# A change to a kernel

A Trainium2 kernel in Tile. Each change is traced through the code before it is run; then its result is given, and at the end why.

## The inputs

From the reference program:

~~~python
D_MODEL = 1024
BATCH = 1
SEQ = 512
DEPTH = 1
CHUNK = 64
EPS = 1e-6
RWKV_HEAD = 64
RWKV_HEADS = 8
RWKV_WIDTH = RWKV_HEADS * RWKV_HEAD
DECAY_LORA = 64
ICLR_LORA = 64
GATE_LORA = 128
GN_EPS = 64e-5
MLSTM_HEADS = 4
MLSTM_DK = 64
MLSTM_DV = 128
MLSTM_QK = MLSTM_HEADS * MLSTM_DK
MLSTM_WIDTH = MLSTM_HEADS * MLSTM_DV
CONV_WIDTH = 4
GATE_SOFTCAP = 15.0
MIX_WIDTH = RWKV_WIDTH + MLSTM_WIDTH
RWKV_COLS = 3 * RWKV_WIDTH + DECAY_LORA + ICLR_LORA + GATE_LORA
MLSTM_COLS = 2 * MLSTM_QK + 2 * MLSTM_WIDTH + 2 * MLSTM_HEADS
IN_COLS = RWKV_COLS + MLSTM_COLS
N_GROUPS = 4
EXPERTS_PER_GROUP = 8
N_EXPERTS = N_GROUPS * EXPERTS_PER_GROUP
TOP_K = 2
D_EXPERT = 256
D_CONV = D_MODEL
CONV_WIDTH_2 = 31
SSM_EXPAND = 2
D_INNER = SSM_EXPAND * D_MODEL
HEAD_DIM = 64
N_SSM_HEADS = D_INNER // HEAD_DIM
D_STATE = 128
SSM_CONV_WIDTH = 4
D_XBC = D_INNER + 2 * N_GROUPS * D_STATE
D_FF = ((8 * D_MODEL // 3 + 255) // 256) * 256
NORM_EPS = 1e-6
LN_EPS = 1e-5
def setup_inputs(seed=0):
    out = dict(first_inputs(seed))
    for name, value in second_inputs(seed + 1).items():
        if name != "x":
            out[name + "_2"] = value
    return out
def setup_inputs(seed=0):
    import zlib
    import numpy as np
    out = dict(_drawn_inputs(seed))
    spreads = {}
    factors = {'ada_b': 4.462,
     'mix_norm_w': 7.935,
     'rwkv_w_up': 22.04,
     'rwkv_k_k': 200.0,
     'rwkv_k_a': 4.494,
     'rwkv_gn_w': 64.0,
     'rwkv_gn_b': 200.0,
     'mlstm_conv_b': 200.0,
     'mlstm_i_b': 64.0,
     'mlstm_hn_w': 64.0,
     'ffn_norm_w': 31.816,
     'moe_b_group': 64.0,
     'moe_b_router': 64.0,
     'b_ada_mix_2': 5.571,
     'conv_dw_b_2': 8.0,
     'conv_ln_w_2': 3.976,
     'conv_ln_b_2': 35.732,
     'ssm_conv_b_2': 8.0,
     'd_skip_2': 8.0,
     'ssm_norm_w_2': 3.068,
     'b_ada_ffn_2': 4.781,
     'rwkv_w0': 8.0,
     'mlstm_conv_w': 8.0,
     'mlstm_f_b': 8.0}
    for name, (base, spread) in spreads.items():
        noise = np.random.default_rng([zlib.crc32(name.encode()), seed]).standard_normal(out[name].shape)
        drawn = base * np.exp(spread * noise) if base else spread * noise
        out[name] = __import__('jax').numpy.asarray(drawn.astype(out[name].dtype))
    for name, factor in factors.items():
        out[name] = (out[name] * factor).astype(out[name].dtype)
    return out
~~~

## The kernel

This version passes the check below. Parts that the changes do not touch are left out, as marked.

~~~python
import math
from contextlib import ExitStack, contextmanager
import concourse.bass as bass
import concourse.tile as tile
from concourse import mybir
from concourse._compat import with_exitstack
F32 = mybir.dt.float32
F32R = mybir.dt.float32r
I32 = mybir.dt.int32
AF = mybir.ActivationFunctionType
ALU = mybir.AluOpType
AX = mybir.AxisListType
PSUM = bass.MemoryType.PSUM
DRAM = bass.MemoryType.DRAM
NK = 8
NT = 4
DECAY = math.exp(-0.5)
class Kern:
    def __init__(self, ctx, tc, a):
        self.ctx, self.tc, self.nc, self.a = ctx, tc, tc.nc, a
        self.pc = self.pg = ctx.enter_context(tc.tile_pool(name="const", bufs=1))
        self.pw = ctx.enter_context(tc.tile_pool(name="weights", bufs=1))
        self.pb = None
        self.nb = {}
        self.ps = ctx.enter_context(tc.tile_pool(name="psum", bufs=1, space=PSUM))
        self.pd = ctx.enter_context(tc.tile_pool(name="dram", bufs=1, space=DRAM))
        self.cols, self.rows = {}, {}
        self.bg, self.credit = {}, {}
        self.uid = 0
        self.consts()
    @contextmanager
    def stage(self, name, **nb):
        with self.tc.tile_pool(name=name, bufs=1, reuse_waits="tile") as pool:
            self.pb = self.pc = pool
            self.nb = nb
            yield
    LATER = (600, 0)
    @contextmanager
    def right(self, name):
        with self.tc.tile_pool(name=name, bufs=1, side="right", reuse_waits="tile") as pool:
            yield pool
    def later(self, gen, q=0):
        self.bg.setdefault(q, []).append(gen)
    def pump(self, n=1, q=0):
        self.credit[q] = self.credit.get(q, 0) + n
        gens = self.bg.get(q, [])
        while self.credit[q] >= 1:
            if not gens:
                self.credit[q] = 0
                break
            try:
                with self.tc.high_priority(offset=-self.LATER[q]):
                    next(gens[0])
                self.credit[q] -= 1
            except StopIteration:
                gens.pop(0)
    def drain(self, q=0):
        while self.bg.get(q):
            self.pump(1, q)
    def u(self, shape=(128, 512), dt=F32, name="u"):
        return self.pb.tile(list(shape), dt, name=name, tag="u2", bufs=self.nb["u2"])
    def v4(self, shape, dt=F32, name="v"):
        return self.pb.tile(list(shape), dt, name=name, tag="v4", bufs=self.nb["v4"])
    def half(self, shape, dt=F32, name="half"):
        return self.pr.tile(list(shape), dt, name=name, tag="h8", bufs=1)
    def r(self, shape, dt=F32, name="r", bufs=1):
        return self.pb.tile(list(shape), dt, name=name, tag="r_" + name, bufs=bufs)
    def big(self, shape=(128, 8, 512), dt=F32, name="big"):
        return self.pg.tile(list(shape), dt, name=name, tag="big", bufs=2)
    def keep(self, shape, dt=F32, name="keep"):
        self.uid += 1
        return self.pg.tile(list(shape), dt, name="%s_%d" % (name, self.uid))
    def mm(self, shape=(128, 512), name="mm"):
        return self.ps.tile(list(shape), F32, name=name, tag="mm", bufs=3)
    def pt(self, shape=(128, 512), name="pt"):
        return self.ps.tile(list(shape), F32, name=name, tag="pt", bufs=5)
    def spill(self, t):
        d = self.pd.tile([128, 512], F32, name="spill%d" % self.uid)
        self.uid += 1
        self.nc.gpsimd.dma_start(d, t)
        return d
    def fetch(self, d):
        t = self.u(name="fetch")
        self.nc.gpsimd.dma_start(t, d)
        return t
    def consts(self):
        nc, pc = self.nc, self.pc
        g = nc.gpsimd
        self.ones = pc.tile([128, 128], F32, name="ones")
        g.memset(self.ones, 1.0)
        self.ident = pc.tile([128, 128], F32, name="ident")
        g.affine_select(self.ident, self.ones, pattern=[[1, 128]], base=0, channel_multiplier=-1,
                        compare_op=ALU.is_equal, fill=0.0)
        self.eps = pc.tile([128, 1], F32, name="eps")
        g.memset(self.eps, 1e-6)
        self.mhalf = pc.tile([128, 16], F32, name="mhalf")
        g.memset(self.mhalf, -0.5)
    def sheet(self, items, pool, q=None):
        nc = self.nc
        cur, at, groups = None, 0, []
        for name, ap in items:
            r, done = ap.shape[0], 0
            while done < r:
                if cur is None or at == 128 or (done == 0 and r <= 128 < at + r):
                    cur = self.u([128, 128], name="sheet")
                    groups.append([cur, 0, []])
# ... lines 107 to 113 left out
        for t, rows, parts in groups:
# ... lines 115 to 117 left out
            c = pool.tile([128, rows], F32, name="cols%d" % self.uid)
            nc.vector.tensor_copy(c, p[:, :rows])
            for name, d0, a0, n, r in parts:
                for i in range(n):
                    self.cols[name, d0 + i] = c[:, a0 + i:a0 + i + 1]
                if n == r:
                    self.cols[name] = c[:, a0:a0 + n]
    DEEP = dict(wraw=8, whi=5, wlo=5)
    def wblock(self, w, n0, width, k0=0, nk=NK, deep=False):
        nc = self.nc
        m = nk * width
        if deep:
            get = lambda t, dt: self.pm.tile([128, 1024], dt, name="m" + t, tag="m" + t, bufs=self.DEEP[t])
        else:
            get = lambda t, dt: self.pw.tile([128, 1024], dt, name=t, tag=t, bufs=3 if t == "wraw" else 2)
        raw, hi, lo = get("wraw", F32), get("whi", F32R), get("wlo", F32R)
        r3, h3, l3 = (t[:, :m].rearrange("p (k n) -> p k n", n=width) for t in (raw, hi, lo))
        src = w[k0 * 128:(k0 + nk) * 128, n0:n0 + width].rearrange("(k p) n -> p k n", p=128)
        nc.sync.dma_start(r3, src)
        nc.scalar.activation(hi[:, :m], raw[:, :m], AF.Copy)
        nc.vector.tensor_tensor(lo[:, :m], raw[:, :m], hi[:, :m].bitcast(F32), op=ALU.subtract)
        return h3, l3
    def wraw(self, src, nk):
        raw = self.pw.tile([128, 1024], F32, name="wraw", tag="wraw", bufs=3)
        r = raw.rearrange("p (k n) -> p k n", k=nk)
        self.nc.sync.dma_start(r, src)
        return r
    def split(self, hi, lo, src):
        self.nc.scalar.activation(hi, src, AF.Copy)
        self.nc.vector.tensor_tensor(lo, src, hi.bitcast(F32), op=ALU.subtract)
    def mm3(self, out, lh, ll, rh, rl, start=True, stop=True):
        t = self.nc.tensor
        t.matmul(out, lh, rh, start=start, stop=False)
        t.matmul(out, lh, rl, start=False, stop=False)
        t.matmul(out, ll, rh, start=False, stop=stop)
    def proj_f(self, out, w, m0, mw, x, nk=NK):
        for k in range(nk):
            self.mm3(out, w[0][:, k, m0:m0 + mw], w[1][:, k, m0:m0 + mw], x[0][:, k], x[1][:, k],
                     start=(k == 0), stop=(k == nk - 1))
    def silu_c(self, name):
        t = self.keep([128, 8], name="silu")
        self.nc.scalar.activation(t, self.cols[name], AF.Silu)
        return t
    def ada_acc(self, cs, w, n0, width=1024):
        nc = self.nc
        V = nc.vector
        acc = self.v4([128, 1024], name="acc") if width == 1024 else self.u(name="acc")
        nq = 1024 // width
        for q0 in range(0, 8, nq):
            raw = self.v4([128, nq, width], name="araw")
            nc.sync.dma_start(raw, w[q0 * 128:(q0 + nq) * 128, n0:n0 + width].rearrange("(q p) n -> p q n", p=128))
            for i in range(nq):
                q = q0 + i
                if q == 0:
                    V.tensor_scalar(acc, raw[:, i], cs[:, 0:1], None, op0=ALU.mult)
                else:
                    V.scalar_tensor_tensor(acc, raw[:, i], cs[:, q:q + 1], acc, op0=ALU.mult, op1=ALU.add)
            yield acc
    def ada_cols(self, cs, w, n0, bias, name, scale_by=None, part=None):
        nc = self.nc
        if part:
            k0, kn, c = 4, 4, self.cols[name]
        else:
            k0, kn = 0, 8 if part is None else 4
            c = self.cols[name] = self.keep([128, 8], name="ada")
        for acc in self.ada_acc(cs, w, n0 + k0 * 128, kn * 128):
            yield
        p = self.pt([128, 8], name="adap")
        for j in range(kn):
            nc.tensor.matmul(p[:, j:j + 1], acc[:, j * 128:(j + 1) * 128], self.ones[:, 0:1], start=True, stop=True)
        s = slice(k0, k0 + kn)
        nc.vector.tensor_tensor(c[:, s], p[:, 0:kn], bias[:, s], op=ALU.add)
        if scale_by is not None:
            nc.vector.scalar_tensor_tensor(c[:, s], c[:, s], 1.0, scale_by[:, s], op0=ALU.add, op1=ALU.mult)
        yield
    def ada_row(self, cs, w, n0, b, name, scale_by=None):
        nc = self.nc
        for acc in self.ada_acc(cs, w, n0):
            yield
        dst = self.pd.tile([1, 1024], F32, name="row_" + name)
        for h in range(2):
            s = slice(h * 512, (h + 1) * 512)
            r = self.u([1, 512], name="arow")
            br = self.u([1, 512], name="brow")
            nc.sync.dma_start(br, b[:, s])
            p = self.pt([1, 512], name="rowp")
            nc.tensor.matmul(p, self.ones[:, 0:1], acc[:, s], start=True, stop=True)
            nc.vector.tensor_tensor(r, p, br, op=ALU.add)
            if scale_by is not None:
                sr = self.u([1, 512], name="srow")
                nc.sync.dma_start(sr, scale_by[:, s])
                nc.vector.scalar_tensor_tensor(r, r, 1.0, sr, op0=ALU.add, op1=ALU.mult)
            nc.gpsimd.dma_start(dst[:, s], r)
        self.rows[name] = dst
        yield
    def row(self, name):
        r = self.v4([128, 1024], name="row")
        self.nc.gpsimd.dma_start(r, self.rows[name].to_broadcast([128, 1024]))
        return r
    def rstd(self, xs):
        nc = self.nc
        st = self.pb.tile([128, 4], F32, name="rstd", tag="stat", bufs=8)
        for j in range(2):
            junk = self.u(name="junk")
            nc.scalar.activation(junk, xs[j], AF.Square, accum_out=st[:, j:j + 1])
        nc.vector.tensor_tensor(st[:, 2:3], st[:, 0:1], st[:, 1:2], op=ALU.add)
        nc.vector.tensor_scalar(st[:, 2:3], st[:, 2:3], 1.0 / 1024, 1e-6, op0=ALU.mult, op1=ALU.add)
        nc.gpsimd.tensor_tensor(st[:, 3:4], st[:, 2:3], self.mhalf[:, 0:1], op=ALU.pow)
        return st[:, 3:4]
    def to_features(self, xs):
        out = []
        for k in range(NK):
            p = self.pt(name="xtp")
            for t in range(NT):
# ... lines 232 to 234 left out
            if k % 2:
                self.nc.vector.tensor_copy(h, p)
            else:
                self.nc.scalar.activation(h, p, AF.Copy)
            out.append(h)
        return out
    def modulate(self, xT, R, scale, shift, keep=False):
        nc = self.nc
        hi, lo = self.big(dt=F32R, name="hhi"), self.big(dt=F32R, name="hlo")
        for k in range(NK):
            src, s, b = xT[k], scale[:, k:k + 1], shift[:, k:k + 1]
            x = self.u(name="xm") if keep else src
            if R is None:
                nc.vector.tensor_scalar(x, src, s, None, op0=ALU.mult)
            else:
                nc.vector.scalar_tensor_tensor(x, src, s, R, op0=ALU.mult, op1=ALU.mult)
            nc.scalar.activation(hi[:, k], x, AF.Identity, bias=b)
            nc.vector.scalar_tensor_tensor(lo[:, k], x, b, hi[:, k].bitcast(F32), op0=ALU.add, op1=ALU.subtract)
        return hi, lo
    def spread(self, col4):
        p = self.pt(name="spread")
        for t in range(NT):
            self.nc.tensor.matmul(p[:, t * 128:(t + 1) * 128], col4[:, t:t + 1].to_broadcast([128, 128]), self.ident,
                                  start=True, stop=True)
        return p
    def residual(self, xsrc, w, y, gate, dst=None, nk=NK, features=True, dstT=None, logits=None, mul=None, back=False):
        nc = self.nc
        Te = nc.tensor
        view = lambda ap, t, c: ap[t * 128:(t + 2) * 128, c:c + 256].rearrange("(t p) c -> p t c", p=128)
        ss = self.keep([128, 6, 4], name="ss")
        pieces, xT = [], []
        for j in range(4):
            c0 = j * 256
            ps = [self.mm([128, 2, 256], name="pres") for _ in range(2)]
            ks = list(range(0, nk, 4))
            for n, k0 in enumerate(reversed(ks) if back else ks):
                kn = min(4, nk - k0)
                hi, lo = self.wblock(w, c0, 256, k0, kn)
                for t in range(NT):
                    s = slice(t * 128, (t + 1) * 128)
                    for k in range(kn):
                        xh, xl = y[0][k0 + k][:, s], y[1][k0 + k][:, s]
                        first = n == 0 and k == 0 and t % 2 == 0
                        last = n == len(ks) - 1 and k == kn - 1
                        o = ps[t // 2][:, t % 2]
                        Te.matmul(o, xh, hi[:, k], start=first, stop=False, skip_group_check=True)
                        Te.matmul(o, xl, hi[:, k], start=False, stop=False, skip_group_check=True)
                        Te.matmul(o, xh, lo[:, k], start=False, stop=last, skip_group_check=True)
                self.pump(2)
            g = gate[:, None, c0:c0 + 256].to_broadcast([128, 2, 256])
            row = []
            for i in range(2):
                x = self.u([128, 2, 256], name="xres")
                nc.sync.dma_start(x, view(xsrc, 2 * i, c0))
                y_ = self.u([128, 2, 256], name="gy")
                nc.vector.tensor_tensor(y_, ps[i], g, op=ALU.mult)
                nc.vector.tensor_tensor(x, x, y_, op=ALU.add)
                for t in range(2):
                    nc.scalar.activation(y_[:, t], x[:, t], AF.Square, accum_out=ss[:, j, 2 * i + t:2 * i + t + 1])
                if dst is not None:
                    nc.gpsimd.dma_start(view(dst, 2 * i, c0), x)
                row.append(x)
            pieces.append(row)
            for k in range(2 * j, 2 * j + 2):
                if not features:
                    break
                p = self.pt(name="xtp")
# ... lines 302 to 305 left out
                if k % 2:
                    nc.vector.tensor_copy(h, p)
                else:
                    nc.scalar.activation(h, p, AF.Copy)
                xT.append(h)
                if dstT is not None:
                    nc.gpsimd.dma_start(dstT[k], h)
                if logits is not None:
                    pl, wl = logits
                    for t in range(NT):
                        Te.matmul(pl[:, t], h[:, t * 128:(t + 1) * 128], wl[:, k], start=(k == 0 and t == 0),
                                  stop=(k == 7), skip_group_check=True)
            if mul is not None:
                for x in row:
                    nc.vector.tensor_tensor(x, x, mul[:, None, c0:c0 + 256].to_broadcast([128, 2, 256]), op=ALU.mult)
        nc.vector.tensor_reduce(ss[:, 4], ss[:, 0:4].rearrange("p j t -> p t j"), axis=AX.X, op=ALU.add)
        nc.vector.tensor_scalar(ss[:, 4], ss[:, 4], 1.0 / 1024, 1e-6, op0=ALU.mult, op1=ALU.add)
        nc.gpsimd.tensor_tensor(ss[:, 5], ss[:, 4], self.mhalf[:, 0:4], op=ALU.pow)
        return pieces, ss[:, 5], xT
    def log1pexp(self, out, z, sign):
        V, A = self.nc.vector, self.nc.scalar
        sh = [128, z.shape[1], z.shape[2]]
        t = lambda nm: self.pb.tile(sh, F32, name=nm, tag=nm, bufs=1)
# ... lines 329 to 345 left out
def vec(ap):
    return ap.rearrange("o (r c) -> (o r) c", c=128)
def taps(ap):
    return ap.rearrange("o j (r c) -> (o j r) c", c=128)
class RWKV:
    HEADS = (slice(0, 64), slice(64, 128))
    PACE = 1
    def __init__(self, K, h, w_in):
        self.K, self.h, self.w = K, h, w_in
        nc, pc = K.nc, K.pr
        g = nc.gpsimd
        P = lambda n, w=128: pc.tile([128, w], F32, name=n)
        self.strict, self.incl = P("rw_strict", 64), P("rw_incl", 64)
        for m, op in ((self.strict, ALU.is_gt), (self.incl, ALU.is_ge)):
            g.memset(m, 1.0)
            for q in self.HEADS:
                g.affine_select(m[q], m[q], pattern=[[1, 64]], base=0, channel_multiplier=-1, compare_op=op, fill=0.0)
        self.mhead = P("rw_head")
        g.memset(self.mhead, 0.0)
        for q in self.HEADS:
            g.memset(self.mhead[q, q.start:q.stop], 1.0)
        self.mlow = P("rw_low", 64)
        g.memset(self.mlow, 0.0)
        for q in self.HEADS:
            g.memset(self.mlow[q.start + 32:q.stop, 0:32], 1.0)
        self.mean = P("rw_mean")
        g.tensor_scalar(self.mean, self.mhead, 1.0 / 64, 0.0, op0=ALU.mult, op1=ALU.add)
        self.rst = P("rw_rst", 512)
        g.memset(self.rst, 1.0)
        g.memset(self.rst.rearrange("p (c t) -> p c t", t=64)[:, :, 0:1], 0.0)
        self.om = P("rw_om", 14)
        nc.vector.tensor_scalar(self.om, K.cols["mu"], -1.0, 1.0, op0=ALU.mult, op1=ALU.add)
        self.oka = P("rw_oka", 4)
        nc.vector.tensor_scalar(self.oka, K.cols["k_a"], -1.0, 1.0, op0=ALU.mult, op1=ALU.add)
        self.gneps = P("rw_gneps", 1)
        g.memset(self.gneps, 64e-5)
        self.l8 = P("rw_l8", 1)
        g.memset(self.l8, 8.0 * math.log(2.0))
        self.pcs = pc.tile([128, 4, 8], F32, name="rw_pc")
        self.lora = [K.u(name="lora") for _ in range(2)]
        for j, n in enumerate(("rwkv_w_up", "rwkv_a_up")):
            g.memset(self.lora[j], 0.0)
            nc.sync.dma_start(self.lora[j][j * 64:j * 64 + 64], K.a[n][0])
    def shifted(self, i, name, out=None):
        K, nc = self.K, self.K.nc
# ... lines 391 to 396 left out
        nc.scalar.activation(u, p3, AF.Copy, scale=self.om[:, i:i + 1])
# ... lines 398 to 401 left out
    def project(self):
        K, nc = self.K, self.K.nc
# ... lines 404 to 432 left out
        for p in range(4):
            c1 = lambda n: K.cols[n][:, p:p + 1]
            q5 = K.pr.tile([128, 8, 5, 64], F32, name="q5", tag="q5", bufs=4)
# ... lines 436 to 438 left out
            L = sg[p]
            V.tensor_tensor_scan(L, self.rst, L, 0.0, op0=ALU.mult, op1=ALU.add)
            Pt = K.pr.tile([128, 8, 65], F32, name="P", tag="Ppad", bufs=2)
# ... lines 442 to 464 left out
    def pair(self, out, lhsT, rhs, start=True, stop=True):
        for s in self.HEADS:
            self.K.nc.tensor.matmul(out[s], lhsT[s], rhs[s], start=start, stop=stop)
    def solve(self):
        K, nc = self.K, self.K.nc
# ... lines 470 to 480 left out
        A = K.v4([128, 32, 32], name="Amat")
        T = self.T = K.v4([128, 32, 32], name="Tmat")
# ... lines 483 to 495 left out
    def join(self):
        K, nc = self.K, self.K.nc
        V, g = nc.vector, nc.gpsimd
        AT, T, qs = self.AT, self.T, self.qs
        DD = K.big([128, 2, 32, 64], name="DD")
# ... lines 501 to 510 left out
        for p in range(4):
# ... lines 512 to 515 left out
            X = K.u([128, 8, 64], name="X")
# ... lines 517 to 524 left out
    def scan(self):
        K, nc = self.K, self.K.nc
        V, A, Te, g = nc.vector, nc.scalar, nc.tensor, nc.gpsimd
        tile = lambda n, w=128, b=4: K.pr.tile([128, w], F32, name=n, tag="rw_" + n, bufs=b)
        self.Y = [K.u(name="yr") for _ in range(4)]
        NX = 4
        x4s, bts = [], []
        for i in range(NX):
            x4 = K.u([128, 4, 128], name="x4")
            bt = K.pr.tile([128, 128], F32, name="rw_bt%d" % i)
# ... lines 535 to 542 left out
        def prep(n):
# ... lines 544 to 558 left out
            MT = tile("MT", 128, 5)
# ... lines 560 to 564 left out
        def first(n):
            c, p = divmod(n, 4)
            s1, MT, al, BT = units[n][:4]
            q1 = K.mm([128, 512], name="pq1")
            o = q1[:, 0:128]
            Te.matmul(o, BT, s1[:, 256:384], start=True, stop=(c == 0))
            if c:
                Te.matmul(o, al, St[p], start=False, stop=True)
            R1 = tile("R1")
            A.activation(R1, o, AF.Copy)
            units[n][4:6] = [q1, R1]
        def second(n):
            c, p = divmod(n, 4)
            q1, R1 = units[n][4:6]
            o = q1[:, 128:256]
            Te.matmul(o, self.TT[:, p * 8 + c], R1, start=True, stop=True)
            SA = tile("SA")
            A.activation(SA, o, AF.Copy, scale=-1.0)
            units[n][6] = SA
# ... lines 584 to 627 left out
        K, nc = self.K, self.K.nc
# ... lines 629 to 665 left out
class MLSTM:
    def __init__(self, K, h, w_in):
        self.K, self.h, self.w = K, h, w_in
        nc, pc, g = K.nc, K.pc, K.nc.gpsimd
        self.pick = pc.tile([128, 4, 4], F32, name="ml_pick")
        g.memset(self.pick, 1.0)
        g.affine_select(self.pick, self.pick, pattern=[[1, 4], [-1, 4]], base=0, channel_multiplier=0,
                        compare_op=ALU.is_equal, fill=0.0)
        self.neg = pc.tile([128, 128], F32, name="ml_neg")
        g.memset(self.neg, 0.0)
        g.affine_select(self.neg, self.neg, pattern=[[1, 128]], base=0, channel_multiplier=-1,
                        compare_op=ALU.is_ge, fill=-30000.0)
        self.gb = pc.tile([128, 8], F32, name="ml_gb")
        for j, n in enumerate(("mlstm_i_b", "mlstm_f_b")):
            nc.sync.dma_start(self.gb[:, j * 4:j * 4 + 4], K.a[n].to_broadcast([128, 4]))
    def proj(self, c0, width=128):
        K = self.K
        wb = K.wblock(self.w, 1792 + c0, width)
        p = K.mm(name="pin")
        K.proj_f(p[0:width], wb, 0, width, self.h)
        K.pump(3, 1)
        return p
    def project(self):
        K, nc = self.K, self.K.nc
# ... lines 690 to 693 left out
        gt = K.pc.tile([128, 4, 8], F32, name="gt")
# ... lines 695 to 743 left out
    def decays(self):
        K, nc = self.K, self.K.nc
# ... lines 746 to 761 left out
        colb = K.pc.tile([128, 4, 4], F32, name="ml_colb")
        V.tensor_copy(colb, pcb)
        self.m, self.rows, self.colb = m, rows, colb
    def mix(self, Y):
        K, nc = self.K, self.K.nc
# ... lines 767 to 812 left out
        rs = K.pc.tile([128, 2, 16], F32, name="ml_rs")
# ... lines 814 to 824 left out
def first_mixer(K):
# ... lines 826 to 829 left out
    K.cs2 = cs2
# ... lines 831 to 833 left out
    for n0, b, name, by in sections:
        K.later(K.ada_cols(cs, ada_w, n0, b, name, by, part=0))
    K.drain()
    xs = []
    for t in range(NT):
        xs.append([K.u(name="x") for _ in range(2)])
        for j in range(2):
            nc.sync.dma_start(xs[t][j], a["x"][0, t * 128:(t + 1) * 128, j * 512:(j + 1) * 512])
    for t in range(NT):
        r = K.rstd(xs[t])
        for x in xs[t]:
            V.tensor_scalar(x, x, r, None, op0=ALU.mult)
    xT = K.to_features(xs)
    for n0, b, name, by in sections:
        K.later(K.ada_cols(cs, ada_w, n0, b, name, by, part=1))
    K.drain()
    h = K.modulate(xT, None, K.cols["scale_m"], K.cols["shift_m"])
# ... lines 851 to 868 left out
    with K.right("rwkv") as K.pr:
# ... lines 870 to 876 left out
        Y = {}
# ... lines 878 to 889 left out
    x1 = [K.pd.tile([128, 512], F32, name="x1_%d" % k) for k in range(NK)]
    moe = MoE(K, x1)
    K.pm = K.late.enter_context(K.right("moe_weights"))
    moe.router()
    gate = K.row("gate_m")
    pl = K.pt([128, 4, 36], name="plog")
    scr, shr = K.row("scale_f"), K.row("shift_f")
    pieces, rstd, _ = K.residual(a["x"][0], a["w_out"][0], (his, los), gate, dstT=x1, logits=(pl, moe.wr), mul=scr,
                                 back=True)
    moe.prefetch()
    moe.take(pieces, rstd, pl, shr)
    return moe
class MoE:
    CAP = 64
    def __init__(self, K, x1):
        self.K, self.x1 = K, x1
    def router(self):
        K, nc, a = self.K, self.K.nc, self.K.a
        V, G, Te = nc.vector, nc.gpsimd, nc.tensor
        self.rev = K.keep([128, 32], name="rev")
        G.iota(self.rev, pattern=[[-1, 32]], base=32, channel_multiplier=0, allow_small_or_imprecise_dtypes=True)
        self.io = K.keep([128, 64], name="io64")
        G.iota(self.io, pattern=[[1, 64]], base=1, channel_multiplier=0, allow_small_or_imprecise_dtypes=True)
        self.e64 = K.keep([128, 32], name="e64")
        G.iota(self.e64, pattern=[[self.CAP, 32]], base=0, channel_multiplier=0, allow_small_or_imprecise_dtypes=True)
        self.before = K.pc.tile([128, 128], F32, name="before")
        G.affine_select(self.before, K.ones, pattern=[[1, 128]], base=0, channel_multiplier=-1,
                        compare_op=ALU.is_gt, fill=0.0)
        K.sheet([("scale_f", vec(K.rows["scale_f"])), ("shift_f", vec(K.rows["shift_f"]))], K.pc)
        self.wr = wr = K.u([128, 8, 36], name="wr")
        for w, s, n in (("moe_w_group", 0, 4), ("moe_w_router", 4, 32)):
            nc.sync.dma_start(wr[:, :, s:s + n], a[w][0].rearrange("(k p) n -> p k n", p=128))
        br = K.pc.tile([128, 36], F32, name="br")
        nc.sync.dma_start(br[:, 0:4], a["moe_b_group"].to_broadcast([128, 4]))
        nc.sync.dma_start(br[:, 4:36], a["moe_b_router"].to_broadcast([128, 32]))
        p = K.pt([128, 36], name="plc")
        for k in range(8):
            Te.matmul(p, K.cols["shift_f"][:, k:k + 1].to_broadcast([128, 128]), wr[:, k], start=(k == 0), stop=(k == 7))
        self.lc = K.pc.tile([128, 36], F32, name="lconst")
        V.tensor_tensor(self.lc, p, br, op=ALU.add)
        V.tensor_tensor(wr, wr, K.cols["scale_f"][:, :, None].to_broadcast([128, 8, 36]), op=ALU.mult)
    def first_max(self, vals, n, name):
        K, V = self.K, self.K.nc.vector
# ... lines 933 to 941 left out
        oh = K.r(sh, name=name)
        V.tensor_tensor(oh, rev, t.to_broadcast(sh), op=ALU.is_equal)
        return oh, mx
    def take(self, pieces, rstd, pl, shr):
        K, nc = self.K, self.K.nc
        V, A, G, Te = nc.vector, nc.scalar, nc.gpsimd, nc.tensor
        lg = K.r([128, 4, 36], name="lg")
        V.tensor_tensor(lg, pl, rstd[:, :, None].to_broadcast([128, 4, 36]), op=ALU.mult)
        V.tensor_tensor(lg, lg, self.lc[:, None, :].to_broadcast([128, 4, 36]), op=ALU.add)
        M = self.route(lg)
        self.rank(M)
        self.oh = self.onehot(0)
        late = K.r([128, 4], name="rstd2")
        V.scalar_tensor_tensor(late, M[:, :, 0], 0.0, rstd, op0=ALU.mult, op1=ALU.add)
        rstd = late
        self.hhi = K.big([128, 4, 1024], F32R, name="hthi")
        self.hlo = K.big([128, 4, 1024], F32R, name="htlo")
        for j in range(4):
            c = slice(j * 256, (j + 1) * 256)
            for i in range(2):
                x = pieces[j][i]
                for t in range(2):
                    n = 2 * i + t
                    V.scalar_tensor_tensor(x[:, t], x[:, t], rstd[:, n:n + 1], shr[:, c], op0=ALU.mult, op1=ALU.add)
                hi, lo = self.hhi[:, 2 * i:2 * i + 2, c], self.hlo[:, 2 * i:2 * i + 2, c]
                K.split(hi, lo, x)
        self.weigh()
    def route(self, lg):
        K, nc = self.K, self.K.nc
# ... lines 971 to 982 left out
        O = []
# ... lines 984 to 987 left out
        M = K.r([128, 4, 32], name="M")
# ... lines 989 to 991 left out
    def rank(self, M):
        K, nc = self.K, self.K.nc
        V, Te = nc.vector, nc.tensor
        pr = K.pt([128, 5, 32], name="prank")
        flat = lambda x: x.rearrange("p t e -> p (t e)")
        Te.matmul(flat(pr[:, 0:4]), self.before, flat(M), start=True, stop=False, skip_group_check=True)
        for n in range(3, -1, -1):
            Te.matmul(flat(pr[:, 4 - n:5]), K.ones, flat(M[:, 0:n + 1]), start=False, stop=(n == 0),
                      skip_group_check=True)
        self.rm = K.keep([128, 4, 32], name="rankm")
        V.scalar_tensor_tensor(self.rm, pr[:, 0:4], 1.0, M, op0=ALU.add, op1=ALU.mult)
        self.pr = pr
    def weigh(self):
        K, nc = self.K, self.K.nc
        V, A = nc.vector, nc.scalar
# ... lines 1007 to 1021 left out
        e = K.r([128, 4, 1], name="e")
        V.tensor_tensor(e, m2, m1, op=ALU.subtract)
        A.activation(e, e, AF.Exp)
        w1 = K.r([128, 4, 1], name="w1")
# ... lines 1026 to 1031 left out
        slot = K.r([128, 4, 32], name="slot")
        V.tensor_tensor(slot, rank, self.e64[:, None, :].to_broadcast([128, 4, 32]), op=ALU.add)
        V.tensor_tensor(slot, slot, fits, op=ALU.mult)
# ... lines 1035 to 1038 left out
        for j in range(2):
# ... lines 1040 to 1047 left out
            if j == 0:
                V.tensor_copy(self.over, q2)
            else:
                V.tensor_tensor(self.over, self.over, q2, op=ALU.add)
            V.tensor_tensor(q, O[j], fits, op=ALU.mult)
# ... lines 1053 to 1055 left out
    def onehot(self, g):
        K = self.K
        oh = K.pm.tile([128, 4, 4, 64], F32R, name="oh", tag="oh", bufs=1)
        K.nc.vector.tensor_tensor(oh, self.io[:, None, None, :].to_broadcast([128, 4, 4, 64]),
                                  self.rm[:, :, 4 * g:4 * g + 4, None].to_broadcast([128, 4, 4, 64]), op=ALU.is_equal)
        return oh
    def gather(self, g):
        K, nc = self.K, self.K.nc
        V, A, Te = nc.vector, nc.scalar, nc.tensor
        oh = self.oh
        xs = K.pb.tile([128, 8, 4, 2, 64], F32R, name="xs", tag="xs", bufs=2)
        for part, src in enumerate((self.hhi, self.hlo)):
            for k2 in range(4):
                p = K.pt([128, 2, 4, 64], name="pxs")
                for i in range(2):
                    k = k2 * 2 + i
                    for t in range(NT):
                        Te.matmul(p[:, i], src[:, t, k * 128:(k + 1) * 128], oh[:, t],
                                  start=(t == 0), stop=(t == NT - 1))
                A.activation(xs[:, k2 * 2:k2 * 2 + 2, :, part], p, AF.Copy)
                if part == 1 and k2 == 3 and g < 7:
                    self.oh = self.onehot(g + 1)
                yield xs
    def block(self, *args):
        self.n += 1
        return self.K.wblock(*args, deep=self.n % 3 != 1)
    def prefetch(self):
        wg, wu = self.K.a["moe_w_gate"][0], self.K.a["moe_w_up"][0]
        self.n = 1
        self.ahead = [self.block(w[0], 0, 256, kh * 4, 4) for w in (wg, wu) for kh in range(2)]
    def experts(self):
        K, nc, a = self.K, self.K.nc, self.K.a
        V, A, G, Te = nc.vector, nc.scalar, nc.gpsimd, nc.tensor
        wg, wu, wd = (a[n][0] for n in ("moe_w_gate", "moe_w_up", "moe_w_down"))
        self.ys = K.pd.tile([2048, 1024], F32, name="ys")
        ii = K.pc.tile([128, 64], F32, name="ii64")
        V.tensor_copy(ii[0:64], K.ident[0:64, 0:64])
        V.tensor_copy(ii[64:128], K.ident[64:128, 64:128])
        block = self.block
        ahead = self.ahead
        nxt = self.gather(0)
        for xs in nxt:
            pass
        self.overflow()
        tail = None
        for e in range(32):
            if e % 4 == 0 and e:
                for xs in nxt:
                    pass
            if e % 4 == 0 and e < 28:
                nxt = self.gather(e // 4 + 1)
            cur, e4 = xs if e % 4 == 0 else cur, e % 4
            gu = K.u(name="gu")
            pg = K.mm([128, 2, 256], name="pgu")
            for j, w in enumerate((wg, wu)):
                for kh in range(2):
                    hi, lo = ahead.pop(0) if ahead else block(w[e], 0, 256, kh * 4, 4)
                    for k in range(4):
                        x = cur[:, kh * 4 + k, e4].rearrange("p a b -> p (a b)")
                        Te.matmul(pg[:, j], x, hi[:, k], start=(kh == 0 and k == 0), stop=False)
                        Te.matmul(pg[:, j], x, lo[:, k], start=False, stop=(kh == 1 and k == 3))
            V.tensor_copy(gu, pg.rearrange("p a b -> p (a b)"))
            if e < 28:
                for _ in range(2):
                    xs = next(nxt)
            if tail is not None:
                tail()
            ph = K.pt([128, 4, 64], name="ph")
            for f in range(4):
                Te.matmul(ph[:, f], gu[:, f * 128:(f + 1) * 128], ii, start=True, stop=True)
            sl = K.r([128, 2, 64], name="sl")
            A.activation(sl, ph[:, 0:2], AF.Silu)
            V.tensor_tensor(sl, sl, ph[:, 2:4], op=ALU.mult)
            ah = K.pb.tile([128, 2, 64], F32R, name="ah", tag="ah", bufs=3)
            al = K.pb.tile([128, 2, 64], F32R, name="al", tag="al", bufs=3)
            K.split(ah, al, sl)
            wds = [block(wd[e], j * 512, 512, 0, 2) for j in range(2)]
            def tail(e=e, ah=ah, al=al, wds=wds):
                yo = K.v4([64, 1024], name="yo")
                for j in range(2):
                    pd = K.mm([64, 512], name="pdn")
                    hi, lo = wds[j]
                    for f in range(2):
                        K.mm3(pd, ah[:, f], al[:, f], hi[:, f], lo[:, f], start=(f == 0), stop=(f == 1))
                    (V.tensor_copy if j else lambda o, i: A.activation(o, i, AF.Copy))(yo[:, j * 512:(j + 1) * 512], pd)
                nc.gpsimd.dma_start(self.ys[e * 64:(e + 1) * 64, :], yo)
            if e == 28:
                self.x = K.pb.tile([128, 8, 512], F32, name="x1T", tag="xs", bufs=2)
                for k in range(8):
                    nc.sync.dma_start(self.x[:, k], self.x1[k])
        tail()
    def overflow(self):
        K, nc, a = self.K, self.K.nc, self.K.a
        V, A, Te = nc.vector, nc.scalar, nc.tensor
        wg, wu, wd = (a[n][0] for n in ("moe_w_gate", "moe_w_up", "moe_w_down"))
        most = nc.values_load(self.most[0:1, 0:1], min_val=0, max_val=512)
        with K.tc.If(most > self.CAP):
            hT = K.pb.tile([128, 8, 512], F32, name="ohT", tag="xs", bufs=2)
# ... lines 1154 to 1165 left out
            for e in range(32):
                act = []
                R = K.spread(self.over[:, :, e])
                for f in range(2):
                    ps = []
                    for w in (wg, wu):
                        wr = K.wraw(w[e][:, f * 128:(f + 1) * 128].rearrange("(k p) n -> p k n", p=128), 8)
                        p = K.mm(name="pov")
                        for k in range(8):
# ... lines 1175 to 1181 left out
                for j in range(2):
                    wr = K.wraw(wd[e][:, j * 512:(j + 1) * 512].rearrange("(k p) n -> p k n", p=128), 2)
                    for i in range(4):
                        p = K.mm(name="pov")
# ... lines 1186 to 1195 left out
    def combine(self, x3):
        K, nc = self.K, self.K.nc
        V, A, G, Te = nc.vector, nc.scalar, nc.gpsimd, nc.tensor
        fin, gate = K.cols["fin"], K.cols["gate_f"]
        sums = K.pc.tile([128, 8, 2], F32, name="sums")
# ... lines 1201 to 1204 left out
        for t in range(NT):
            for j in range(2):
                y = K.pm.tile([128, 1024], F32, name="yg", tag="mwraw", bufs=K.DEEP["wraw"])
# ... lines 1208 to 1211 left out
        def add_up(t, sq):
            for k in range(8):
                Te.matmul(prow[:, t * 128:(t + 1) * 128], sums[:, k], sq[:, k], start=(k == 0), stop=(k == 7))
# ... lines 1215 to 1239 left out
        st = K.pc.tile([128, 3, 4], F32, name="moe_st")
# ... lines 1241 to 1256 left out
def first_moe(K, moe):
    moe.experts()
    x3 = K.pd.tile([512, 1024], F32, name="x3")
    return x3, moe.combine(x3)
class Mixer2:
    def __init__(self, K, xsrc, h):
        self.K, self.x, self.h = K, xsrc, h
        a, nc, pc, g = K.a, K.nc, K.pc, K.nc.gpsimd
        self.w = a["w_in_2"][0]
        K.sheet([
            ("db", vec(a["conv_dw_b_2"])), ("lw", vec(a["conv_ln_w_2"])), ("lb", vec(a["conv_ln_b_2"])),
            ("sb", vec(a["ssm_conv_b_2"])), ("sn", vec(a["ssm_norm_w_2"])), ("sw", taps(a["ssm_conv_w_2"])),
            ("dw", taps(a["conv_dw_w_2"])),
        ], pc)
        self.tri = pc.tile([128, 128], F32, name="tri")
        g.affine_select(self.tri, K.ones, pattern=[[1, 128]], base=0, channel_multiplier=-1,
                        compare_op=ALU.is_ge, fill=0.0)
        self.mean = pc.tile([128, 128], F32, name="mean1024")
        g.memset(self.mean, 1.0 / 1024)
        self.dtb = pc.tile([128, 32], F32, name="dtb")
        nc.gpsimd.dma_start(self.dtb, a["dt_bias_2"].to_broadcast([128, 32]))
        self.am = pc.tile([128, 32], F32, name="am")
        nc.gpsimd.dma_start(self.am, a["a_log_2"].to_broadcast([128, 32]))
        nc.scalar.activation(self.am, self.am, AF.Exp)
        self.dsk = pc.tile([128, 16], F32, name="dsk")
        d = a["d_skip_2"].rearrange("o (i h) -> h o i", h=2)
        for hh in range(2):
            nc.gpsimd.dma_start(self.dsk[hh * 64:hh * 64 + 64], d[hh].to_broadcast([64, 16]))
        self.rg = pc.tile([128, 5, 8], F32, name="rg")
    def proj(self, c0, width=128):
        K = self.K
        wb = K.wblock(self.w, c0, width)
        p = K.mm(name="pin")
        K.proj_f(p[0:width], wb, 0, width, self.h)
        return p
    def conv_in(self):
        K, nc = self.K, self.K.nc
        self.uc = []
        K.later(self.conv31())
        for i in range(8):
# ... lines 1297 to 1300 left out
            u = K.pb.tile([128, 542], F32, name="uc", tag="uc", bufs=8)
# ... lines 1302 to 1307 left out
    def conv31(self):
        K, nc = self.K, self.K.nc
        V, A = nc.vector, nc.scalar
# ... lines 1311 to 1326 left out
    def col_sums(self, x):
        p = self.K.pt([128, 4], name="pms")
        for c in range(4):
            self.K.nc.tensor.matmul(p[:, c:c + 1], x[:, c * 128:(c + 1) * 128], self.K.ones[:, 0:1], start=True, stop=True)
        return p
    def rsqrt4(self, r, p, n, eps):
        V, G = self.K.nc.vector, self.K.nc.gpsimd
        V.tensor_scalar(r[:, 0:4], p, 1.0 / n, eps, op0=ALU.mult, op1=ALU.add)
        G.tensor_tensor(r[:, 4:8], r[:, 0:4], self.K.mhalf[:, 0:4], op=ALU.pow)
        return r[:, 4:8]
    def conv_norm(self):
        K, nc = self.K, self.K.nc
# ... lines 1339 to 1364 left out
    def conv_out(self):
        K, nc = self.K, self.K.nc
        V, A = nc.vector, nc.scalar
# ... lines 1368 to 1393 left out
    def conv4(self, i):
        K, nc = self.K, self.K.nc
        V, A = nc.vector, nc.scalar
        p = self.proj(4096 + i * 128)
        c = K.u(name="xbc")
        w = lambda j: K.cols["sw"][:, j * 24 + i:j * 24 + i + 1]
        A.activation(c, p, AF.Identity, scale=w(3), bias=K.cols["sb"][:, i:i + 1])
        for j in range(3):
            d = 3 - j
            V.scalar_tensor_tensor(c[:, d:], p[:, 0:512 - d], w(j), c[:, d:], op0=ALU.mult, op1=ALU.add)
        return c
    def group_in(self, g):
        K = self.K
# ... lines 1407 to 1421 left out
    def steps(self):
        K, nc = self.K, self.K.nc
# ... lines 1424 to 1433 left out
        sm = lambda n: K.pc.tile([128, 4, 32], F32, name=n)
        self.dt, da, self.acs, self.wd, self.et = sm("ss_dt"), sm("ss_da"), sm("ss_acs"), sm("ss_wd"), sm("ss_et")
        V.tensor_tensor(self.dt, pT, self.dtb[:, None, :].to_broadcast([128, 4, 32]), op=ALU.add)
        K.log1pexp(self.dt, self.dt, sign=1.0)
# ... lines 1438 to 1455 left out
        self.acd = K.pd.tile([32, 512], F32, name="acs_rows")
        nc.gpsimd.dma_start(self.acd, af)
        yield
    def ssd(self, g, tiles):
        K, nc = self.K, self.K.nc
        V, A, Te = nc.vector, nc.scalar, nc.tensor
        B, C, X, Z = tiles[0], tiles[1], tiles[2:6], tiles[6:10]
# ... lines 1463 to 1477 left out
        def decays(i):
            h0 = 8 * g + 2 * i
            E = K.v4([128, 2, 4, 128], name="E")
# ... lines 1481 to 1555 left out
        K, nc, a = self.K, self.K.nc, self.K.a
# ... lines 1557 to 1583 left out
    PACE = (0.9, 0.5, 1.1, 1.0, 1.0, 1.2)
def second_mixer(K, x3, h):
    a = K.a
    m = Mixer2(K, x3, h)
    x4 = K.pd.tile([512, 1024], F32, name="x4")
# ... lines 1589 to 1603 left out
    gate = K.row("gate_m2")
    _, rstd, xT = K.residual(x3, a["w_out_2"][0], (mh, ml), gate, x4)
    return x4, K.modulate(xT, K.spread(rstd), K.cols["scale_f2"], K.cols["shift_f2"])
def second_ffn(K, x4, h, dst):
    a, nc = K.a, K.nc
    V, A = nc.vector, nc.scalar
    gate = K.row("gate_f2")
# ... lines 1611 to 1624 left out
        hi, lo = K.u(dt=F32R, name="fhi"), K.u(dt=F32R, name="flo")
# ... lines 1626 to 1638 left out
def kernel_body(ctx: ExitStack, tc: tile.TileContext, a, out):
    K = Kern(ctx, tc, a)
    with ExitStack() as K.late:
        with K.stage("mix1", u2=19, v4=5):
            moe = first_mixer(K)
        with K.stage("moe", u2=5, v4=4):
            x3, h = first_moe(K, moe)
    with K.stage("mix2", u2=50, v4=4):
        x4, h = second_mixer(K, x3, h)
    with K.stage("ffn", u2=58, v4=2):
        second_ffn(K, x4, h, out)
_INS = [
# ... lines 1651 to 1659 left out
_OUTS = [((1, 512, 1024), "float32")]
def kernel(**inputs):
# ... lines 1662 to 1667 left out
    arrays, args = {}, {}
    for name in _INS:
        a = _np.ascontiguousarray(inputs[name])
        arrays[f"in_{name}_dram"] = a
        args[name] = nc.dram_tensor(f"in_{name}_dram", a.shape, _mybir.dt.from_np(a.dtype),
                                    kind="ExternalInput").ap()
    shape, dtype = _OUTS[0]
    out = nc.dram_tensor("out_0_dram", shape, _mybir.dt.from_np(_np.dtype(dtype)), kind="ExternalOutput").ap()
# ... lines 1676 to 1680 left out
~~~

## The check

Each version is built for the chip and then run in the instruction-level simulator with its race detector on. The run must end, and the outputs must be finite and agree with the reference within bounds. A version can fail by a data race, a semaphore race, a deadlock, NaN or inf, wrong values, a read of memory that it has not written, or a refusal by the build. The simulator fills memory that was never written with NaN and refuses most reads of bytes that still belong to an earlier tile. Tile gives a tile its slot at its first write; tiles of one tag take their slots in the order in which the code first writes them, while other ready work may be reordered; a deadlock over slots is found when the kernel is built.

## Change 1, to the kernel above

~~~diff
--- before.py
+++ after.py
@@ -123,20 +123,24 @@
                 if n == r:
                     self.cols[name] = c[:, a0:a0 + n]
     DEEP = dict(wraw=8, whi=5, wlo=5)
-    def wblock(self, w, n0, width, k0=0, nk=NK, deep=False):
-        nc = self.nc
+    def wload(self, w, n0, width, k0=0, nk=NK, deep=False):
         m = nk * width
         if deep:
             get = lambda t, dt: self.pm.tile([128, 1024], dt, name="m" + t, tag="m" + t, bufs=self.DEEP[t])
         else:
             get = lambda t, dt: self.pw.tile([128, 1024], dt, name=t, tag=t, bufs=3 if t == "wraw" else 2)
-        raw, hi, lo = get("wraw", F32), get("whi", F32R), get("wlo", F32R)
-        r3, h3, l3 = (t[:, :m].rearrange("p (k n) -> p k n", n=width) for t in (raw, hi, lo))
+        raw = get("wraw", F32)
         src = w[k0 * 128:(k0 + nk) * 128, n0:n0 + width].rearrange("(k p) n -> p k n", p=128)
-        nc.sync.dma_start(r3, src)
-        nc.scalar.activation(hi[:, :m], raw[:, :m], AF.Copy)
-        nc.vector.tensor_tensor(lo[:, :m], raw[:, :m], hi[:, :m].bitcast(F32), op=ALU.subtract)
-        return h3, l3
+        self.loaded = self.nc.sync.dma_start(raw[:, :m].rearrange("p (k n) -> p k n", n=width), src).ins
+        return raw, get, m, width
+    def wcut(self, block):
+        raw, get, m, width = block
+        hi, lo = get("whi", F32R), get("wlo", F32R)
+        self.nc.scalar.activation(hi[:, :m], raw[:, :m], AF.Copy)
+        self.nc.vector.tensor_tensor(lo[:, :m], raw[:, :m], hi[:, :m].bitcast(F32), op=ALU.subtract)
+        return tuple(t[:, :m].rearrange("p (k n) -> p k n", n=width) for t in (hi, lo))
+    def wblock(self, *args, **kw):
+        return self.wcut(self.wload(*args, **kw))
     def wraw(self, src, nk):
         raw = self.pw.tile([128, 1024], F32, name="wraw", tag="wraw", bufs=3)
         r = raw.rearrange("p (k n) -> p k n", k=nk)
@@ -257,7 +261,8 @@
             self.nc.tensor.matmul(p[:, t * 128:(t + 1) * 128], col4[:, t:t + 1].to_broadcast([128, 128]), self.ident,
                                   start=True, stop=True)
         return p
-    def residual(self, xsrc, w, y, gate, dst=None, nk=NK, features=True, dstT=None, logits=None, mul=None, back=False):
+    def residual(self, xsrc, w, y, gate, dst=None, nk=NK, features=True, dstT=None, logits=None, mul=None, back=False,
+                 each=None):
         nc = self.nc
         Te = nc.tensor
         view = lambda ap, t, c: ap[t * 128:(t + 2) * 128, c:c + 256].rearrange("(t p) c -> p t c", p=128)
@@ -281,6 +286,8 @@
                         Te.matmul(o, xl, hi[:, k], start=False, stop=False, skip_group_check=True)
                         Te.matmul(o, xh, lo[:, k], start=False, stop=last, skip_group_check=True)
                 self.pump(2)
+                if each is not None:
+                    each()
             g = gate[:, None, c0:c0 + 256].to_broadcast([128, 2, 256])
             row = []
             for i in range(2):
@@ -895,14 +902,15 @@
     pl = K.pt([128, 4, 36], name="plog")
     scr, shr = K.row("scale_f"), K.row("shift_f")
     pieces, rstd, _ = K.residual(a["x"][0], a["w_out"][0], (his, los), gate, dstT=x1, logits=(pl, moe.wr), mul=scr,
-                                 back=True)
-    moe.prefetch()
+                                 back=True, each=moe.prefetch)
+    moe.prefetch_rest()
     moe.take(pieces, rstd, pl, shr)
     return moe
 class MoE:
     CAP = 64
     def __init__(self, K, x1):
         self.K, self.x1 = K, x1
+        self.ahead = []
     def router(self):
         K, nc, a = self.K, self.K.nc, self.K.a
         V, G, Te = nc.vector, nc.gpsimd, nc.tensor
@@ -1076,13 +1084,40 @@
                 if part == 1 and k2 == 3 and g < 7:
                     self.oh = self.onehot(g + 1)
                 yield xs
-    def block(self, *args):
+    def blocks(self):
+        wg, wu, wd = (self.K.a[n][0] for n in ("moe_w_gate", "moe_w_up", "moe_w_down"))
+        for e in range(32):
+            for w in (wg, wu):
+                for kh in range(2):
+                    yield w[e], 0, 256, kh * 4, 4
+            for j in range(2):
+                yield wd[e], j * 512, 512, 0, 2
+    FIRST = "DDDDDSSDDDS"
+    def load(self):
+        if self.n == 0:
+            self.todo = self.blocks()
+        deep = self.FIRST[self.n] == "D" if self.n < len(self.FIRST) else self.n % 3 != 1
         self.n += 1
-        return self.K.wblock(*args, deep=self.n % 3 != 1)
+        self.ahead.append(self.K.wload(*next(self.todo), deep=deep))
     def prefetch(self):
-        wg, wu = self.K.a["moe_w_gate"][0], self.K.a["moe_w_up"][0]
-        self.n = 1
-        self.ahead = [self.block(w[0], 0, 256, kh * 4, 4) for w in (wg, wu) for kh in range(2)]
+        self.seen += 1
+        if self.seen > self.START and self.n < 5:
+            with self.K.tc.issue_after(self.K.loaded):
+                self.load()
+            self.ahead[-1] = self.K.wcut(self.ahead[-1])
+    START = 6
+    n, seen = 0, 0
+    def prefetch_rest(self):
+        while self.n < len(self.FIRST):
+            with self.K.tc.issue_after(self.K.loaded):
+                self.load()
+            if self.n in (6, 7):
+                self.ahead[-1] = self.K.wcut(self.ahead[-1])
+    def block(self):
+        if not self.ahead:
+            self.load()
+        b = self.ahead.pop(0)
+        return b if len(b) == 2 else self.K.wcut(b)
     def experts(self):
         K, nc, a = self.K, self.K.nc, self.K.a
         V, A, G, Te = nc.vector, nc.scalar, nc.gpsimd, nc.tensor
@@ -1092,7 +1127,6 @@
         V.tensor_copy(ii[0:64], K.ident[0:64, 0:64])
         V.tensor_copy(ii[64:128], K.ident[64:128, 64:128])
         block = self.block
-        ahead = self.ahead
         nxt = self.gather(0)
         for xs in nxt:
             pass
@@ -1109,7 +1143,7 @@
             pg = K.mm([128, 2, 256], name="pgu")
             for j, w in enumerate((wg, wu)):
                 for kh in range(2):
-                    hi, lo = ahead.pop(0) if ahead else block(w[e], 0, 256, kh * 4, 4)
+                    hi, lo = block()
                     for k in range(4):
                         x = cur[:, kh * 4 + k, e4].rearrange("p a b -> p (a b)")
                         Te.matmul(pg[:, j], x, hi[:, k], start=(kh == 0 and k == 0), stop=False)
@@ -1129,7 +1163,7 @@
             ah = K.pb.tile([128, 2, 64], F32R, name="ah", tag="ah", bufs=3)
             al = K.pb.tile([128, 2, 64], F32R, name="al", tag="al", bufs=3)
             K.split(ah, al, sl)
-            wds = [block(wd[e], j * 512, 512, 0, 2) for j in range(2)]
+            wds = [block() for j in range(2)]
             def tail(e=e, ah=ah, al=al, wds=wds):
                 yo = K.v4([64, 1024], name="yo")
                 for j in range(2):
~~~

### Trace

1. The hunks, in order.
- `wblock` splits into `wload` (tag `wraw`, pool `pw`, 3 slots, or `mwraw`, pool `pm`, 8 slots; sync DMA; records `self.loaded`) and `wcut` (tags `whi`/`wlo`, 2 slots each, or `mwhi`/`mwlo`, 5 each).
- `residual` gains `each`, called after every `self.pump(2)`.
- `first_mixer` passes `each=moe.prefetch`, then calls `prefetch_rest`; `ahead` starts empty.
- `blocks`, `FIRST`, `load`, `prefetch`, `prefetch_rest`, `block`: expert blocks loaded ahead, some cut at once, under `issue_after(self.K.loaded)`.
- `experts` takes every block from `block()`.

2. `wblock` as `wcut(wload(...))` emits the same DMA, Copy and subtract on `[:, :m]`. `whi` and `wlo` are now declared after the DMA, but slots come at first write, so nothing moves. `wload` returns four items and `wcut` two, which `len(b) == 2` tells apart.

3. Calls of `each` in the first residual. `nk=8` gives `ks = [0, 4]`, so 4 × 2 = 8 calls. `seen > 6` holds at calls 7 and 8, both in `j = 3`. They load blocks 0 and 1 (`FIRST[0]`, `FIRST[1]` are "D") and cut them. `K.pm` and `self.K.loaded` exist by then. These take 2 of 8 `mwraw` slots and 2 of 5 `mwhi`/`mwlo` slots, all free. The `issue_after` edge points to a DMA traced earlier, so it follows program order.

4. `prefetch_rest` starts at `n = 2`. The test `self.n in (6, 7)` comes after the increment, so it means blocks 5 and 6.

| block | content | kind | state on entering `experts` |
|---|---|---|---|
| 0, 1 | e0 gate | D | cut, `mwhi` 1, 2 |
| 2, 3 | e0 up | D | raw in `mwraw` |
| 4 | e0 down j=0 | D | raw in `mwraw` |
| 5 | e0 down j=1 | S | cut, `whi` |
| 6 | e1 gate kh=0 | S | cut, `whi` |
| 7, 8, 9 | e1 gate kh=1, up | D | raw in `mwraw` |
| 10 | e1 down j=0 | S | raw in `wraw` |

`mwraw` has been written 8 times (0 to 4, 7 to 9), exactly its 8 slots, and two are released. `mwhi` holds 2 of 5. `whi` and `wlo` hold 2 of 2 (blocks 5, 6), once the last residual matmuls release theirs. `wraw` holds one of 3 for good (block 10); the raws of 5 and 6 die at their cuts.

5. Does the order of consumption match `blocks()`? Per expert `experts` pops gate kh 0, 1, up kh 0, 1, then `wds` j 0, 1, which is the generator's order; 32 × 6 = 192 blocks, the last being `wd[31]`, j=1. Each has `m = 4 × 256` or `2 × 512 = 1024`, the full tile. The values reach the right matmuls.

6. Does the `overflow` conditional starve on a held slot? It is traced before the expert loop and is scheduled as a unit. Its printed lines use `K.wraw` (tag `wraw`), `xs`, `mm` and `pt`. Block 10 pins one `wraw` slot until e=1. The printed loop takes one `wr` at a time, consumed by the matmuls into `p`, so two free slots serve it. Lines 1154 to 1165, 1175 to 1181 and 1186 to 1195 are left out. No printed line there uses `whi`. The suspicion closes for the printed part.

7. Slots through e=0 and e=1. The holders matter because `tail` of expert e runs after the gate and up matmuls of e+1.
- e=0: blocks 2, 3 are cut (`mwhi` 3, 4), then `wds` cuts 4 (fifth slot); 5 is ready. Blocks 0 to 3 are released by the `pgu` matmuls.
- e=1 gate/up: 6 is ready; 7, 8, 9 are cut into slots that 0 to 3 free, while 4 stays held. `tail(0)` then releases 4 and 5.
- e=1 `wds`: block 10 is cut into `whi`; its wait is on block 5 or 6, whose last readers are `tail(0)` and the e=1 gate matmuls, both traced earlier. `ahead` is empty, so block 11 loads on demand.

8. The steady rule. `load` tests `self.n % 3 != 1` before the increment, so index 11 gives 2 (D), 12 D, 13 S, 14 D, 15 D, 16 S, 17 D. Modulo 6, positions 1 and 4 are S. At e=2, block 10 (S) is held until `tail(1)`, and block 13 needs a second `whi` slot, which 5 and 6 have freed: 2 of 2. Block 16 is cut after `tail(1)`. At e=3, 16 is held and 19 waits for a slot last used by 13 or 10, both read earlier. If slots went strictly in turn, the sequence 5, 6, 10, 13, 16, 19 has 10 after 5, 13 after 6, 16 after 10 and 19 after 13, and every predecessor is finished in program order. For `mwhi` the sequence is 0, 1, 2, 3, 4, 7, 8, 9, 11, 12, 14, 15, 17; five back from 12 is 4, from 14 is 7, from 17 is 9, then 18 follows 11, released by `tail(1)`. At e=31 blocks 186 to 191 keep the pattern and the closing `tail()` releases 190 and 191. No tile waits on a later reader.

9. `mwraw` after the prefetch. Block 11 is the ninth write, with all eight earlier raws cut. `yg` in `combine` shares the tag and comes after every block; its lines are partly left out.

10. Do the early cuts block an engine queue? The cuts of 5 and 6 on ScalarE and VectorE wait for `whi` slots of the `j = 3` residual blocks. Those matmuls need their own cuts, traced earlier, and `ps`, whose slots depend on `j = 2` evacuations, also earlier. The cuts of 0 and 1 wait on their DMAs, and their slots are all free. On the sync queue, blocks 5, 6 and 10 wait for `wraw` slots freed by earlier cuts. No cycle forms.

11. Lifetimes and space. `pw` lives for the whole kernel and `pm` under `K.late`, which spans both stages, so tiles held across the stage change stay valid. `get` closes over these pools. Tags and `bufs` are unchanged, so space does not grow. Every raw tile is written by its DMA before `wcut` reads it, with the wait drawn by Tile from the tile's history. `.ins` and `issue_after` are new calls; the edge is between two sync-queue DMAs and no printed line makes it illegal. No wait leaves with the old `prefetch`.

12. Weighing. No fault follows from the printed lines. The riskiest new access is the cut of block 10 into `whi` with both slots filled by blocks 5 and 6; it is closed by `tail()` standing before `wds = [block() for j in range(2)]`. The remaining risk is a slot deadlock in the unprinted parts of `overflow` with `whi`, `wlo` full and one `wraw` slot pinned, then a refusal of the new calls. The version is expected to pass.

Verdict before the run: it passes the check (chance of passing: 80 in 100).

### Result

The version deadlocked.

~~~text
DeadlockException: Deadlock detected!
Tile mwhi_7828 (needed by I-7830, InstActivation from kernel.py::139) is waiting for a slot of tag 'mwhi' (without tag= or offset=, a tile's tag is its name) of pool 'moe_weights' (bufs=5); all of that tag's slots are held by mwhi_4252, mwhi_4312, mwhi_7756, mwhi_7768, mwhi_7814.
Tile whi_7915 (needed by I-7917, InstActivation from kernel.py::139) is waiting for a slot of tag 'whi' (without tag= or offset=, a tile's tag is its name) of pool 'weights' (bufs=2); all of that tag's slots are held by whi_4367, whi_4373.
Tile mwraw_8048 (needed by I-8049, InstDMACopy from kernel.py::134) is waiting for a slot of tag 'mwraw' (without tag= or offset=, a tile's tag is its name) of pool 'moe_weights' (bufs=8); all of that tag's slots are held by mwraw_4377, mwraw_4379, mwraw_4381, mwraw_7919, mwraw_7927, mwraw_7955, mwraw_7969, mwraw_8040.
Tile wraw_4735 (needed by I-4632, BassTileConditionalBlock from kernel.py::1186) is waiting for a slot of tag 'wraw' (without tag= or offset=, a tile's tag is its name) of pool 'weights' (bufs=3); only 1 of that tag's slots is held (by wraw_4383), but this control-flow block can't start until as many are free as its body uses.
Tile oh_8125 (needed by I-8126, InstTensorTensor from kernel.py::1067) is waiting for a slot of tag 'oh' (without tag= or offset=, a tile's tag is its name) of pool 'moe_weights' (bufs=1); all of that tag's slots are held by oh_4616.
If the tiles on a line above must be live at the same time, raise bufs= for their tag or give some of them another tag.
  line 1710, in kernel: with _tile.TileContext(nc) as tc:
~~~

## Trying a fix

The conditional block's line, for `wraw_4735`, carries the fault: only `wraw_4383` is held, yet the body of `overflow` must find free as many `wraw` slots as it uses, evidently all 3. `wraw_4383` is block 10, the final "S" of `FIRST`, loaded by `prefetch_rest` but left uncut. Its cut needs `whi_7915`, while `whi_4367` and `whi_4373` (blocks 5 and 6) hold both slots until expert matmuls that follow the conditional, so a cycle forms. Step 6 counted two free slots as enough. The `mwhi_7828`, `mwraw_8048` and `oh_8125` lines are work queued behind it. The repair tried here is to leave no uncut `wraw` tile across `overflow`. Cutting block 10 early would need a third `whi` slot; loading it on demand needs none. Blocks 5 and 6 are cut before `overflow`, so no other raw pins `wraw`.

~~~diff
--- before.py
+++ after.py
@@ -1093,5 +1093,5 @@
             for j in range(2):
                 yield wd[e], j * 512, 512, 0, 2
-    FIRST = "DDDDDSSDDDS"
+    FIRST = "DDDDDSSDDD"
     def load(self):
         if self.n == 0:
~~~

All `wraw` slots can drain before the conditional. Block 10 is then loaded by `block()` at e=1; 10 % 3 is 1, so it stays shallow and every later kind is unchanged. Its `whi` waits on block 5, released by `tail(0)`. The message's first waiting `whi` tile, `whi_7915`, is traced after the conditional, which suggests that the body needs no `whi`. No space is added; the remaining risk is a second block-level wait or a race that the deadlock hid. Chance of passing: 88 in 100.

The patched version passed the check.

The run confirms that the uncut block 10 in `wraw` was what stopped the conditional, in the check only, not on a chip. The patch cures the fault for the check and adds no ordering edge. It gives up loading block 10 ahead of `overflow`; ten blocks are still loaded ahead. The try names block 5 as the one on which the `whi` tile of block 10 waits; the slot can come from block 5 or block 6, and the last reader of 6, the e=1 gate matmuls, is traced before `tail(0)`. Part of the body is left out, but the patched build holds both `whi` slots across the `If`, so a body that needed one would have deadlocked there.

## Why change 1 failed

The deciding rule comes from the message: a control-flow block "can't start until as many are free as its body uses". The printed part of the `If` body calls `K.wraw` 32 × (4 + 2) = 192 times on a tag of 3 slots, so it cycles through all of them.

The original `prefetch` cut every block at once through `wblock`, so no `wraw` tile had to stay live across the `If`.

On a chip. The build stops while the instructions are being ordered, so no program exists and nothing reaches a chip.

The trace in hindsight. Step 6 asked the right question and closed it wrongly: "The printed loop takes one `wr` at a time, consumed by the matmuls into `p`, so two free slots serve it." It assumed that slots are only handed out tile by tile inside a conditional, with no count at its entry, just after noting that the block "is scheduled as a unit". Step 4's own table showed block 10 raw in `wraw`, and its cut waits on `whi` slots whose last readers are traced after `self.overflow()`.

Step 8's "No tile waits on a later reader" and step 10's "No cycle forms" leave out the `If` as a waiter. Step 12's "No fault follows from the printed lines" is false for the same reason. It named the pinned slot but placed the risk "in the unprinted parts of `overflow`"; the printed `K.wraw` calls suffice. It also called the cut of block 10 closed by `tail()`, although `tail()` cannot run before the `If`, which waits for that cut. The patched version still enters `overflow` with both `whi` slots full and passes, so that half of the risk in step 12 was harmless by itself, without the uncut block 10. The slot counts of step 4 recount correctly.

To carry over. When a prefetch leaves a tile live across a `tc.If`, list the tags that the body allocates and check that the holders whose last reader is traced after the block leave enough slots of each such tag free. For the tiles that its body allocates, the block needs as many free slots of a tag at entry as they use, which for a body that cycles through the tag here meant all of them.
